# A change to a kernel

A Trainium2 kernel in Tile for eight cores. Each change is traced through the code before it is run; then its result is given, and at the end why.

## The inputs

From the reference program:

~~~python
D_MODEL = 1024
BATCH = 1
SEQ = 2048
DEPTH = 1
CHUNK = 64
N_LEFT_CHUNKS = 8
A_HEADS = 8
A_HEAD_DIM = 64
A_WIDTH = A_HEADS * A_HEAD_DIM
REL_CLIP = 128
R_HEADS = 8
R_KEY_DIM = 64
R_VAL_DIM = 128
R_QK_WIDTH = R_HEADS * R_KEY_DIM
R_V_WIDTH = R_HEADS * R_VAL_DIM
ROPE_BASE = 10000.0
NORM_EPS = 1e-6
GN_EPS = 1e-5
NEG_INF = -1e30
IN_SPLITS = (A_WIDTH, A_WIDTH, A_WIDTH, A_WIDTH, R_QK_WIDTH, R_QK_WIDTH, R_V_WIDTH, R_V_WIDTH, D_MODEL, D_MODEL)
IN_WIDTH = 4 * A_WIDTH + 2 * R_QK_WIDTH + 2 * R_V_WIDTH + 2 * D_MODEL
kernel_name = "hybrid_chunk_attn_retention_gated"
_drawn_inputs = setup_float32
def setup_float32(seed: int = 0) -> dict:
    key = jax.random.key(0)
    ks = jax.random.split(key, 10)
    x = jax.random.normal(ks[0], (BATCH, SEQ, D_MODEL), jnp.float32)
    norm_gain = 1.0 + 0.01 * jax.random.normal(ks[1], (DEPTH, D_MODEL), jnp.float32)
    w_in = jax.random.normal(ks[2], (DEPTH, D_MODEL, IN_WIDTH), jnp.float32) * D_MODEL ** -0.5
    rel_bias = 0.5 * jax.random.normal(ks[3], (DEPTH, A_HEADS, 2 * REL_CLIP + 1), jnp.float32)
    gn_gain = 1.0 + 0.01 * jax.random.normal(ks[4], (DEPTH, R_V_WIDTH), jnp.float32)
    w_out_attn = jax.random.normal(ks[5], (DEPTH, A_WIDTH, D_MODEL), jnp.float32) * A_WIDTH ** -0.5
    w_out_ret = jax.random.normal(ks[6], (DEPTH, R_V_WIDTH, D_MODEL), jnp.float32) * R_V_WIDTH ** -0.5
    w_out = jax.random.normal(ks[7], (DEPTH, D_MODEL, D_MODEL), jnp.float32) * D_MODEL ** -0.5
    final_gain = 1.0 + 0.01 * jax.random.normal(ks[8], (D_MODEL,), jnp.float32)
    return {"x": x, "norm_gain": norm_gain, "w_in": w_in, "rel_bias": rel_bias,
            "gn_gain": gn_gain, "w_out_attn": w_out_attn, "w_out_ret": w_out_ret,
            "w_out": w_out, "final_gain": final_gain}
def setup_float32(seed=0):
    import zlib
    import numpy as np
    out = dict(_drawn_inputs(seed))
    spreads = {}
    factors = {'norm_gain': 7.951, 'rel_bias': 5.108, 'gn_gain': 8.0, 'final_gain': 5.996}
    for name, (base, spread) in spreads.items():
        noise = np.random.default_rng([zlib.crc32(name.encode()), seed]).standard_normal(out[name].shape)
        drawn = base * np.exp(spread * noise) if base else spread * noise
        out[name] = __import__('jax').numpy.asarray(drawn.astype(out[name].dtype))
    for name, factor in factors.items():
        out[name] = (out[name] * factor).astype(out[name].dtype)
    return out
def setup_inputs():
    return {k: jnp.asarray(v).astype(jnp.bfloat16) for k, v in setup_float32(0).items()}
~~~

## The kernel

This version passes the check below.

~~~python
from contextlib import ExitStack
import ml_dtypes
import numpy as np
import concourse.bass as bass
import concourse.tile as tile
from concourse import mybir
from concourse.libnrt import PhysicalAddress
from concourse.replica_groups import get_dma_mask_from_physical, logical_to_physical_core_id
F32 = mybir.dt.float32
BF16 = mybir.dt.bfloat16
F16 = mybir.dt.float16
I32 = mybir.dt.int32
AF = mybir.ActivationFunctionType
ALU = mybir.AluOpType
AX = mybir.AxisListType
ENG = mybir.EngineType
BIG = 60000.0
GROUPS = [list(range(8))]
def input_shard_spec():
    return {"x": (None, ("core_a", "core_b", "hbm"), None)}
def _tables():
    h = np.arange(8, dtype=np.float64)
    lg = np.log1p(-np.exp2(-5.0 - h))
    krows = np.zeros((8, 7, 768), np.float32)
    for r in range(8):
        krows[r, 0, :max(0, 512 - 256 * r)] = -BIG
    krows[:, 1, 0:384] = 1.0
    krows[:, 2, 128:512] = 1.0
    krows[:, 3, 0:64] = BIG
    krows[:, 4, 128:192] = BIG
    krows[:, 5, 576:640] = BIG
    krows[:, 6, 704:768] = BIG
    qrows = np.zeros((7, 256), np.float32)
    qrows[0, :] = BIG
    qrows[3, 64:128] = -BIG
    qrows[4, 192:256] = -BIG
    qrows[5, 0:64] = -BIG
    qrows[6, 128:192] = -BIG
    qrows = qrows.reshape(7, 2, 128)[:, :, ::-1].reshape(7, 256)
    inv = np.power(10000.0, -np.arange(32, dtype=np.float64) / 32)
    ang = np.arange(2048, dtype=np.float64)[:, None] * inv[None]
    cos, sin = np.cos(ang), np.sin(ang)
    rot = np.concatenate([cos, cos, -sin, sin], axis=1)
    rot = rot.reshape(8, 2, 128, 128).transpose(0, 2, 1, 3).reshape(8, 128, 256)
    k = np.arange(128)[:, None]
    q = np.arange(128)[None, :]
    dmat = np.exp(np.abs(q - k)[:, None, :] * lg[None, :, None]) * 0.125
    dmat = dmat * ((k // 64) <= (q // 64))[:, None, :]
    j = np.arange(128)
    qd = np.zeros((128, 4, 128))
    g128 = np.zeros((128, 4))
    for pr in range(4):
        for half in range(2):
            hh = 2 * pr + half
            sl = slice(64 * half, 64 * half + 64)
            qd[sl, pr, :] = 0.125 * np.exp((j + 1.0) * lg[hh])[None]
            g128[sl, pr] = np.exp(128.0 * lg[hh])
    kd = np.exp((127.0 - j)[:, None] * lg[None, :])
    sw = np.zeros((8, 128, 7, 4))
    for r in range(8):
        for s in range(min(r, 7)):
            sw[r, :, s, :] = g128 ** (2 * (r - 1 - s))
    rep = lambda a: np.broadcast_to(a.reshape(1, 128, -1), (8, 128, a.size // 128))
    pair = np.concatenate([(k % n == q % n) / 1024.0 for n in (64, 32)], axis=1)
    blobf = np.concatenate([rot, rep(kd), rep(g128), sw.reshape(8, 128, 28)], axis=2)
    eye = np.eye(128)
    blobh = np.concatenate([2 * eye, eye[::-1], dmat.reshape(128, 1024), qd.reshape(128, 512)], axis=1)
    krows = np.broadcast_to(krows.reshape(8, 7, 3, 1, 256), (8, 7, 3, 8, 256)).reshape(8, 7, 6144)
    qrows = np.broadcast_to(qrows.reshape(7, 1, 256), (7, 8, 256)).reshape(7, 2048)
    return dict(
        krows=krows.astype(np.float16), qrows=qrows.astype(np.float16),
        blobf=np.ascontiguousarray(blobf.astype(np.float32)),
        blobh=blobh.astype(np.float16), pair=np.ascontiguousarray(pair.astype(np.float32)),
    )
def _peer(arm, rank):
    base = arm.logical - arm.logical % 8
    node = int(arm) // 128
    phys = logical_to_physical_core_id(base + rank, node % 4, trn_type="TRN2")
    return phys
def kernel(tc: tile.TileContext, ins: dict, outs: list) -> None:
    nc = tc.nc
    T = {n: nc.inline_tensor(a, name="tab_" + n) for n, a in _tables().items()}
    x, w_in = ins["x"], ins["w_in"]
    out = outs[0]
    pid = nc.partition_id()
    def mask_of(arm, rank):
        return get_dma_mask_from_physical(arm.pa.phys % 128, _peer(arm, rank) % 128)
    def inc_of(arm, rank):
        return bin(get_dma_mask_from_physical(_peer(arm, rank) % 128, arm.pa.phys % 128)).count("1")
    def send_to(cc, arm, rank, moves, sem):
        pa = PhysicalAddress.from_phys(_peer(arm, rank))
        dst_of = lambda dst: bass.Dst(dst, rid=arm.pa.rid, pnc=pa.pnc, write_sem=sem.sem)
        cc.remote_dma_fused([bass.RemoteDMATransfer(
            dma_engine_mask=mask_of(arm, rank), pieces=[([bass.Src(src)], [dst_of(dst)]) for dst, src in moves])])
    with ExitStack() as es:
        P = lambda n, b=1: es.enter_context(tc.tile_pool(name=n, bufs=b))
        const = P("const")
        wring = P("wring", 8)
        main = P("main")
        work = P("work", 2)
        one = P("one", 1)
        psA = es.enter_context(tc.psum_pool(name="psA", bufs=2))
        psT = es.enter_context(tc.psum_pool(name="psT", bufs=1))
        psS = es.enter_context(tc.psum_pool(name="psS", bufs=1))
        psP = es.enter_context(tc.psum_pool(name="psP", bufs=2))
        psO = es.enter_context(tc.psum_pool(name="psO", bufs=1))
        dram = es.enter_context(tc.tile_pool(name="dram", bufs=1, space=bass.MemoryType.DRAM))
        es.enter_context(tc.manual_schedule(engines={ENG.PE, ENG.SP}))
        pace = dram.tile([32, 2], BF16, name="pace")
        loaded = []
        def new_w(shape=(128, 8, 512), name="w"):
            if len(loaded) >= 2:
                n = len(loaded)
                nc.sync.dma_start(out=pace[n:n + 1, :], in_=loaded[n - 2])
            t = wring.tile(list(shape), BF16, name=name, tag="w")
            loaded.append(t[127:128, shape[1] - 1, shape[2] - 2:shape[2]])
            return t
        eps = const.tile([128, 1], F32, name="eps")
        nc.gpsimd.memset(eps[:], 1e-6)
        std = const.tile([128, 8], F32, name="std")
        nc.scalar.activation(std[:, 7:8], eps[:], AF.Sqrt)
        wz = work.tile([128, 512], F16, name="wz", tag="pP")
        nc.vector.memset(wz[:], 0.0)
        wps = psA.tile([128, 512], F32, name="wps", tag="mm")
        def warm(n, c=512):
            for _ in range(n):
                nc.tensor.matmul(wps[:, 0:c], lhsT=wz[:, 0:128], rhs=wz[:, 0:c], start=True, stop=True)
        ident = const.tile([128, 128], F16, name="ident")
        nc.gpsimd.memset(ident[:], 0.0)
        nc.gpsimd.affine_select(out=ident[:], in_=ident[:], compare_op=ALU.not_equal, fill=1.0, base=0, pattern=[[-1, 128]], channel_multiplier=1)
        ones = work.tile([128, 128], F16, name="ones", tag="t2")
        nc.gpsimd.memset(ones[:], 1.0)
        warm(5)
        def load_w(src, kt):
            t = new_w()
            nc.sync.dma_start(out=t[:, :kt, :], in_=src)
            return t
        def win(c0):
            return w_in[0, :, c0:c0 + 512].rearrange("(kt p) c -> p kt c", p=128)
        def load_win(c0):
            return load_w(win(c0), 8)
        xt = main.tile([128, 2, 1024], BF16, name="xt")
        gain8 = [const.tile([8, 128], BF16, name="gain8_%d" % i) for i in range(2)]
        rel = const.tile([8, 257], BF16, name="rel")
        blobf = const.tile([128, 296], F32, name="blobf")
        pairs = const.tile([128, 256], F32, name="pairs")
        blobh = const.tile([128, 1792], F16, name="blobh")
        Kaug = main.tile([128, 7182], F16, name="Kaug", tag="kaug")[0:71, 0:6144].rearrange("p (s h k) -> p s h k", s=3, h=8)
        Qaug = main.tile([71, 8, 256], F16, name="Qaug")
        nc.sync.dma_start(out=xt[:, 0, :], in_=x[0, 0:128, :])
        nc.sync.dma_start(out=gain8[0][:], in_=ins["norm_gain"][0, :].rearrange("(kt p) -> kt p", p=128))
        nc.sync.dma_start(out=xt[:, 1, :], in_=x[0, 128:256, :])
        nc.gpsimd.dma_start(out=gain8[1][:], in_=ins["gn_gain"][0, :].rearrange("(kt p) -> kt p", p=128))
        def load_parts(c0, n):
            w = new_w()
            for i in range(n):
                kts = slice(8 // n * i, 8 // n * (i + 1))
                nc.sync.dma_start(out=w[:, kts, :], in_=win(c0)[:, kts, :])
            return w
        wv = load_parts(1024, 4)
        nc.sync.dma_start(out=rel[:], in_=ins["rel_bias"][0, :, :])
        gain32 = const.tile([128, 16], F32, name="gain32")
        E = const.tile([8, 384], BF16, name="E")
        nc.gpsimd.tensor_copy(E[:, 0:128], rel[:, 256:257].to_broadcast([8, 128]))
        nc.gpsimd.tensor_copy(E[:, 128:384], rel[:, 256:0:-1])
        Eh = const.tile([8, 128], F16, name="Eh")
        nc.gpsimd.tensor_copy(Eh[:], E[:, 0:128])
        pg = psP.tile([128, 16], F32, name="pgain", tag="st")
        def gains(i):
            nc.tensor.matmul(pg[:, 8 * i:8 * i + 8], lhsT=gain8[i][:], rhs=ident[0:8, 0:8], start=True, stop=True, skip_group_check=True)
            nc.scalar.activation(gain32[:, 8 * i:8 * i + 8], pg[:, 8 * i:8 * i + 8], AF.Copy)
        wvr = [load_parts(3072, 4)]
        wk = load_parts(512, 2)
        wkr = load_win(2560)
        nc.sync.dma_start(out=blobf[:], in_=T["blobf"][bass.ds(pid, 1), :, :].rearrange("o p c -> p (o c)"))
        wvr.append(load_win(3584))
        Ed = dram.tile([8, 384], BF16, name="Ed")
        nc.sync.dma_start(out=Ed[:], in_=E[:])
        Ehd = dram.tile([8, 128], F16, name="Ehd")
        nc.sync.dma_start(out=Ehd[:], in_=Eh[:])
        wq = load_win(0)
        nc.sync.dma_start(out=Qaug[64:71, :, :].rearrange("p h q -> p (h q)"), in_=T["qrows"][:, :])
        nc.sync.dma_start(out=Kaug[64:71, :, :, :].rearrange("p s h k -> p (s h k)"), in_=T["krows"][bass.ds(pid, 1), :, :].rearrange("o p k -> p (o k)"))
        wqr = load_win(2048)
        wga = load_win(1536)
        for b in range(2):
            nc.sync.dma_start(out=Qaug[65 + b:66 + b, :, b * 128:(b + 1) * 128], in_=Ehd[:].unsqueeze(0))
        NB = const.tile([128, 8, 640], BF16, name="NB")
        nc.gpsimd.memset(NB[:, :, 0:384], 0.0)
        src = Ed[:, :]
        def load_NB(h0, h1):
            nc.sync.dma_start(out=NB[:, h0:h1, 384:640], in_=bass.AP(src.tensor, src.offset + 1 + 384 * h0, [[1, 128], [384, h1 - h0], [1, 256]]))
        load_NB(0, 2)
        wgr0 = load_win(4096)
        load_NB(2, 8)
        nc.sync.dma_start(out=blobh[:], in_=T["blobh"][:, :])
        nc.sync.dma_start(out=pairs[:], in_=T["pair"][:, :])
        rot = blobf[:, 0:256].rearrange("p (b c) -> p b c", b=2)
        kd = blobf[:, 256:264]
        g128 = blobf[:, 264:268]
        pair = {64: pairs[:, 0:128], 32: pairs[:, 128:256]}
        sw = blobf[:, 268:296].rearrange("p (s a) -> p s a", s=7)
        qd = blobh[:, 1280:1792].rearrange("p (a q) -> p a q", a=4)
        ident2 = blobh[:, 0:128]
        flip = blobh[:, 128:256]
        dmat = blobh[:, 256:1280].rearrange("p (h q) -> p h q", h=8)
        def rsqrt(dst, v, n):
            y = work.tile([128, 8], F32, name="rs_y")[:, :n]
            t = work.tile([128, 8], F32, name="rs_t")[:, :n]
            nc.vector.tensor_scalar(y.bitcast(I32), v.bitcast(I32), -0.5, float(0x5F3759DF), ALU.mult, ALU.add)
            for it in range(2):
                o = dst if it == 1 else y
                nc.vector.tensor_tensor(t, y, y, ALU.mult)
                nc.vector.scalar_tensor_tensor(t, t, -0.5, v, ALU.mult, ALU.mult)
                nc.vector.scalar_tensor_tensor(o, t, 1.5, y, ALU.add, ALU.mult)
        xT = main.tile([128, 8, 512], BF16, name="xT", tag="ct")[:, :, 0:256]
        hTs = [main.tile([128, 4, 256], F16, name="hT%d" % i) for i in range(2)]
        pts = [None, None]
        def hT(kt, lo=0, hi=256):
            return hTs[kt // 4][:, kt % 4, lo:hi]
        def transpose_x(b):
            bs = slice(b * 128, (b + 1) * 128)
            if b == 0:
                pts[b] = [psT.tile([128, 4, 128], F32, name="pt", tag="tr")[:], psO.tile([128, 4, 128], F32, name="pt", tag="o")[:]]
            else:
                pts[b] = [psA.tile([128, 4, 128], F32, name="pt", tag="mm")[:] for i in range(2)]
            for part in range(2):
                lo = 4 * part
                for kt in range(lo, lo + 4):
                    nc.tensor.matmul(pts[b][part][:, kt % 4, :], lhsT=xt[:, b, kt * 128:(kt + 1) * 128], rhs=ident[:], start=True, stop=True)
                if part == 1 and b == 0:
                    for kt in range(lo, lo + 4):
                        nc.scalar.activation(xT[:, kt, bs], pts[b][1][:, kt % 4, :], AF.Copy, scale=gain32[:, kt:kt + 1])
                else:
                    nc.vector.tensor_tensor(xT[:, lo:lo + 4, bs], pts[b][part], gain32[:, lo:lo + 4].unsqueeze(2).to_broadcast([128, 4, 128]), ALU.mult)
        rstd = const.tile([128, 2], F32, name="rstd")
        rhalf = const.tile([128, 2], F32, name="rhalf")
        dg = const.tile([128, 2, 128], F16, name="dg")
        rb = work.tile([128, 256], F32, name="rb", tag="t1")
        def norm():
            ss = work.tile([128, 2], F32, name="ss")
            junk = [work.tile([128, 1024], BF16, name="junk", tag="pP") for b in range(2)]
            nc.scalar.activation(junk[0][:], xt[:, 0, :], AF.Square, accum_out=ss[:, 0:1])
            nc.scalar.activation(junk[1][:], xt[:, 1, :], AF.Square, accum_out=ss[:, 1:2])
            nc.scalar.activation(std[:, 0:2], ss[:], AF.Sqrt, scale=1.0 / 1024, bias=eps[:])
            nc.vector.reciprocal(rstd[:], std[:, 0:2])
            for b in range(2):
                nc.vector.tensor_scalar(dg[:, b, :], ident[:], rstd[:, b:b + 1], None, ALU.mult)
            nc.vector.tensor_scalar(rhalf[:], rstd[:], 0.5, None, ALU.mult)
        def norm_T():
            pb = psP.tile([128, 256], F32, name="pb", tag="st")
            nc.tensor.matmul(pb[:], lhsT=ones[:], rhs=dg[:].rearrange("p b q -> p (b q)"), start=True, stop=True)
            nc.scalar.activation(rb[:], pb[:], AF.Copy)
            for b, kt in [(b, 4 * part + i) for part in range(2) for b in (1, 0) for i in range(4)]:
                bs = slice(b * 128, (b + 1) * 128)
                nc.vector.scalar_tensor_tensor(hTs[kt // 4][:, kt % 4, bs], pts[b][kt // 4][:, kt % 4, :], gain32[:, kt:kt + 1], rb[:, bs], ALU.mult, ALU.mult)
        Vwin = main.tile([128, 3, 2, 8, 64], F16, name="Vwin")
        def proj_tok(w, b, pool=psA, tag="mm"):
            ps = pool.tile([128, 512], F32, name="psp", tag=tag)
            for kt in range(8):
                nc.tensor.matmul(ps[:], lhsT=hT(kt, b * 128, (b + 1) * 128), rhs=w[:, kt, :], start=(kt == 0), stop=(kt == 7))
            return ps
        def proj_raw(w, ps, n, between=None):
            for i in range(n):
                if i == n - 1 and between:
                    between()
                for b in range(2):
                    for kt in range(8 // n * i, 8 // n * (i + 1)):
                        nc.tensor.matmul(ps[b], lhsT=xT[:, kt, b * 128:(b + 1) * 128], rhs=w[:, kt, :], start=(kt == 0), stop=(kt == 7))
        def proj_feat(w, m2):
            ps = psA.tile([128, 2, 256], F32, name="psf", tag="mm")
            for i in range(2):
                m = 2 * m2 + i
                for kt in range(8):
                    nc.tensor.matmul(ps[:, i, :], lhsT=w[:, kt, m * 128:(m + 1) * 128], rhs=hT(kt), start=(kt == 0), stop=(kt == 7))
            return ps
        with tc.manual_schedule(engines={ENG.Activation, ENG.DVE}), tc.high_priority():
            gains(0)
            transpose_x(0)
            transpose_x(1)
            norm()
            vt = psS.tile([128, 2, 512], F32, name="psp", tag="s")
            vps = [vt[:, b, :] for b in range(2)]
            proj_raw(wv, vps, 4, lambda: gains(1))
            norm_T()
            for b in range(2):
                nc.scalar.activation(Vwin[:, 2, b, :, :], vps[b].rearrange("p (h d) -> p h d", h=8), AF.Copy, scale=rhalf[:, b:b + 1])
        vr = main.tile([128, 2, 1024], F16, name="vr")
        vrps = [psP.tile([128, 512], F32, name="psp", tag="st")[:] for b in range(2)]
        proj_raw(wvr[0], vrps, 2)
        for b in range(2):
            nc.scalar.activation(vr[:, b, 0:512], vrps[b], AF.Copy, scale=rstd[:, b:b + 1])
        kps = [psA.tile([128, 2, 256], F32, name="psf", tag="mm") for m2 in range(2)]
        for kh in range(2):
            for m in range(4):
                for kt in range(4 * kh, 4 * kh + 4):
                    nc.tensor.matmul(kps[m // 2][:, m % 2, :], lhsT=wk[:, kt, m * 128:(m + 1) * 128], rhs=hT(kt), start=(kt == 0 and m % 2 == 0), stop=(kt == 7), skip_group_check=True)
        for m2 in range(2):
            ps = kps[m2]
            for half in range(2):
                sl = slice(64 * half, 64 * half + 64)
                nc.scalar.activation(Kaug[0:64, 2, 4 * m2 + half:4 * m2 + 4:2, :], ps[sl, :, :], AF.Copy)
        qk_tok = main.tile([128, 2, 2, 512], F16, name="qk_tok")
        def rope(ps, b, which):
            v = ps[:].rearrange("p (h d) -> p h d", h=8)
            t1 = work.tile([128, 8, 64], F32, name="t1", tag="t1")
            nc.vector.tensor_tensor(t1[:], v, rot[:, b, 0:64].unsqueeze(1).to_broadcast([128, 8, 64]), ALU.mult)
            t2 = work.tile([128, 8, 64], F32, name="t2", tag="t2")
            for hf in range(2):
                nc.vector.tensor_tensor(
                    t2[:, :, 32 * hf:32 * hf + 32], v[:, :, 32 - 32 * hf:64 - 32 * hf],
                    rot[:, b, 64 + 32 * hf:96 + 32 * hf].unsqueeze(1).to_broadcast([128, 8, 32]), ALU.mult)
            nc.gpsimd.tensor_tensor(
                qk_tok[:, b, which, :].rearrange("p (h d) -> p h d", h=8), t1[:], t2[:], ALU.add)
        for b in range(2):
            rope(proj_tok(wkr, b, psP, "st"), b, 1)
        kw = main.tile([128, 2, 512], F16, name="kw")
        for b in range(2):
            nc.vector.tensor_tensor(
                kw[:, b, :].rearrange("p (h d) -> p h d", h=8),
                qk_tok[:, b, 1, :].rearrange("p (h d) -> p h d", h=8),
                kd.unsqueeze(2).to_broadcast([128, 8, 64]), ALU.mult)
        for b in range(2):
            ps = proj_tok(wvr[1], b)
            nc.scalar.activation(vr[:, b, 512:1024], ps[:], AF.Copy)
        with tc.collective(replica_groups=GROUPS, shared_outs=[Kaug[0:64, 0:2, :, :], Vwin[:, 0:2, :, :, :]], sems=1, alternate_barrier_sems=True) as cc:
            (rv,) = cc.sems
            for arm in tc.SwitchCoreId([ENG.Pool], n=256):
                r = arm.logical % 8
                for d in (1, 2):
                    q = (r + d) % 8
                    moves = []
                    for t, flat in ((Vwin[:], "p b h d -> p (b h d)"), (Kaug[0:64, :, :, :], "p h k -> p (h k)")):
                        moves.append((t[:, 2 - d].rearrange(flat), t[:, 2].rearrange(flat)))
                    if bin(mask_of(arm, q)).count("1") == 16:
                        send_to(cc, arm, q, moves, rv)
                    else:
                        for move in moves:
                            send_to(cc, arm, q, [move], rv)
            cc.wait_inc(rv, 32, acquire=[Kaug[0:64, 0:2, :, :], Vwin[:, 0:2, :, :, :]])
        KV0 = main.tile([128, 4, 128], F32, name="KV0")
        Csend = main.tile([128, 4, 128], BF16, name="Csend")
        gK = main.tile([128, 4, 128], F32, name="gK", tag="gk")
        def q_feat(m2):
            ps = proj_feat(wq, m2)
            for half in range(2):
                sl = slice(64 * half, 64 * half + 64)
                nc.scalar.activation(
                    Qaug[0:64, 4 * m2 + half:4 * m2 + 4:2, :].rearrange("p h (b q) -> p h b q", b=2),
                    ps[sl, :, :].rearrange("p h (b q) -> p h b q", b=2)[:, :, :, ::-1], AF.Copy, scale=0.125)
        q_feat(0)
        for b in range(2):
            for p2 in range(2):
                pool, tag = (psP, "st") if b == 0 else ((psT, "tr"), (psO, "o"))[p2]
                ps = pool.tile([128, 2, 256], F32, name="pskv", tag=tag)
                ac = slice(2 * p2, 2 * p2 + 2)
                for i in range(2):
                    pr = 2 * p2 + i
                    nc.tensor.matmul(ps[:, i, :], lhsT=kw[:, b, pr * 128:(pr + 1) * 128], rhs=vr[:, b, pr * 256:(pr + 1) * 256], start=True, stop=True)
                for half in range(2):
                    sl = slice(64 * half, 64 * half + 64)
                    src = ps[sl, :, 128 * half:128 * half + 128]
                    if b == 0:
                        nc.scalar.activation(KV0[sl, ac, :], src, AF.Copy)
                    else:
                        nc.vector.tensor_tensor(Csend[sl, ac, :], gK[sl, ac, :], src, ALU.add)
                if b == 0:
                    nc.gpsimd.tensor_tensor(gK[:, ac, :], KV0[:, ac, :], g128[:, ac].unsqueeze(2).to_broadcast([128, 2, 128]), ALU.mult)
        Call_t = main.tile([128, 8, 512], BF16, name="Call", tag="ct")
        Call = Call_t[:]
        with tc.collective(replica_groups=GROUPS, shared_outs=[Call], sems=1) as cc:
            (rv,) = cc.sems
            inc = cc.remote_dma_broadcast_einops(Call, Csend[:].rearrange("p a e -> p (a e)"), remote_sem=rv, repeat="R p f -> S p R f")
            cc.wait_inc(rv, inc, acquire=[Call])
        q_feat(1)
        for b in range(2):
            rope(proj_tok(wqr, b), b, 0)
        gaT = main.tile([128, 4, 256], F16, name="gaT")
        gr = main.tile([128, 2, 1024], F16, name="gr")
        thms = {}
        def gate(ps, dst):
            th = work.tile([128, 512], F32, name="th", tag="th")
            nc.scalar.activation(th[:], ps, AF.Tanh, scale=0.5)
            nc.vector.scalar_tensor_tensor(dst, th[:], 1.0, ps, ALU.add, ALU.mult)
        def fillers():
            def steps(w, b, ps):
                for kt in range(8):
                    nc.tensor.matmul(ps[:], lhsT=hT(kt, b * 128, (b + 1) * 128), rhs=w[:, kt, :], start=(kt == 0), stop=(kt == 7))
                    yield
            def feat(w, m2, ps):
                for i in range(2):
                    m = 2 * m2 + i
                    for kt in range(8):
                        nc.tensor.matmul(ps[:, i, :], lhsT=w[:, kt, m * 128:(m + 1) * 128], rhs=hT(kt), start=(kt == 0), stop=(kt == 7))
                        if kt % 2:
                            yield
            for m2 in range(2):
                ps = psA.tile([128, 2, 256], F32, name="psf", tag="mm")
                yield from feat(wga, m2, ps)
                gate(ps[:].rearrange("p m q -> p (m q)"), gaT[:, 2 * m2:2 * m2 + 2, :].rearrange("p m q -> p (m q)"))
            for c in range(2):
                w = load_win(4608) if c else wgr0
                for b in range(2):
                    ps = psA.tile([128, 512], F32, name="psp", tag="mm")
                    yield from steps(w, b, ps)
                    gate(ps[:], gr[:, b, c * 512:(c + 1) * 512])
            thm = thms[0] = main.tile([128, 2, 8, 256], BF16, name="thm", tag="ct")
            for c, which in ((0, 0), (0, 1), (1, 0), (1, 1)):
                w = load_win(5120 + 1024 * which + 512 * c)
                for m2 in range(2):
                    ps = psA.tile([128, 2, 256], F32, name="psf", tag="mm")
                    yield from feat(w, m2, ps)
                    nc.scalar.activation(thm[:, which, 4 * c + 2 * m2:4 * c + 2 * m2 + 2, :], ps[:], AF.Tanh, scale=0.5)
        fgen = fillers()
        def fill(n):
            for _ in range(n):
                if next(fgen, "end") == "end":
                    return False
            return True
        go = [main.tile([128, 1536], F16, name="go%d" % b) for b in range(2)]
        recs, pPs, pTs, sums = {}, {}, {}, {}
        def at_S(b, h):
            sp = psS.tile([128, 1024], F32, name="sp", tag="s")
            q = Qaug[0:71, h, 128 * b:128 * b + 128]
            if b == 0:
                nc.tensor.matmul(sp[:, 0:512], lhsT=q, rhs=Kaug[0:71, 0:2, h, :], start=True, stop=True)
                nc.tensor.matmul(sp[:, 512:640], lhsT=q, rhs=Kaug[0:71, 2, h, 0:128], start=True, stop=True)
            else:
                nc.tensor.matmul(sp[:, 0:128], lhsT=q, rhs=Kaug[0:71, 0, h, 128:256], start=True, stop=True)
                nc.tensor.matmul(sp[:, 128:384], lhsT=q, rhs=Kaug[0:71, 1, h, :], start=False, stop=True, skip_group_check=True)
                nc.tensor.matmul(sp[:, 384:512], lhsT=q, rhs=Kaug[0:71, 2, h, 0:128], start=False, stop=True, skip_group_check=True)
                nc.tensor.matmul(sp[:, 512:640], lhsT=q, rhs=Kaug[0:71, 2, h, 128:256], start=True, stop=True)
            nm = work.tile([128, 1], F32, name="nm")
            ns = work.tile([128, 640], F32, name="ns")
            nc.vector.tensor_tensor_reduce(ns[:], sp[:, 0:640], NB[:, h, :], -1.0, 3.0e38, ALU.add, ALU.min, nm[:])
            sm = work.tile([128, 1], F32, name="sme")
            pP = pPs[b, h] = work.tile([128, 640], F16, name="pP", tag="pP")
            nc.scalar.activation(pP[:], ns[:], AF.Exp, scale=-1.0, bias=nm[:], accum_out=sm[:])
            rec = recs[b, h] = work.tile([128, 1], F32, name="rec", bufs=4)
            nc.vector.reciprocal(rec[:], sm[:])
            sums[8 * b + h] = sm
        def at_T(b, h):
            tp = psP.tile([128, 5, 128], F16, name="tp", tag="st")
            for kb in range(5):
                nc.tensor.transpose(tp[:, kb, :], pPs[b, h][:, kb * 128:(kb + 1) * 128], ident[:])
            pT = pTs[b, h] = work.tile([128, 5, 128], F16, name="pT", tag="pT")
            if h % 2:
                nc.vector.tensor_copy(pT[:], tp[:])
            else:
                nc.scalar.activation(pT[:], tp[:], AF.Copy)
        def at_O(b, h):
            op = psO.tile([128, 64], F32, name="op", tag="o")
            for kb in range(5):
                nc.tensor.matmul(op[:], lhsT=pTs[b, h][:, kb, :], rhs=Vwin[:, (b + kb) // 2, (b + kb) % 2, h, :], start=(kb == 0), stop=(kb == 4))
            hs = slice(64 * h, 64 * h + 64)
            nc.vector.tensor_scalar(go[b][:, hs], op[:], recs[b, h][:], None, ALU.mult)
        St = main.tile([128, 2, 4, 2, 128], BF16, name="St")
        qbd = main.tile([128, 2, 4, 2, 128], F16, name="qbd")
        nc.gpsimd.memset(St[:], 0.0)
        nc.gpsimd.memset(qbd[:], 0.0)
        acc = main.tile([128, 4, 128], F32, name="acc", tag="gk")
        for s in range(7):
            dst = acc if s == 0 else work.tile([128, 4, 128], F32, name="sacc", tag="t1")
            nc.gpsimd.tensor_tensor(dst[:], Call[:, s, :].rearrange("p (a e) -> p a e", a=4), sw[:, s, :].unsqueeze(2).to_broadcast([128, 4, 128]), ALU.mult)
            if s:
                nc.gpsimd.tensor_tensor(acc[:], acc[:], dst[:], ALU.add)
        for half in range(2):
            sl = slice(64 * half, 64 * half + 64)
            nc.gpsimd.tensor_copy(St[sl, 0, :, half, :], acc[sl, :, :])
            t = work.tile([128, 4, 128], F32, name="st1", tag="t1")
            nc.gpsimd.tensor_tensor(t[sl, :, :], acc[sl, :, :], g128[sl, :].unsqueeze(2).to_broadcast([64, 4, 128]), ALU.mult)
            nc.gpsimd.tensor_tensor(St[sl, 1, :, half, :], t[sl, :, :], KV0[sl, :, :], ALU.add)
        def retention(b):
            tq = psT.tile([128, 8, 128], F16, name="tq", tag="tr")
            for w in range(2):
                for pr in range(4):
                    nc.tensor.transpose(tq[:, 4 * w + pr, :], qk_tok[:, b, w, pr * 128:(pr + 1) * 128], ident[:])
            kT = one.tile([128, 4, 128], F16, name="kT")
            nc.scalar.activation(kT[:], tq[:, 4:8, :], AF.Copy)
            for half in range(2):
                sl = slice(64 * half, 64 * half + 64)
                nc.scalar.activation(qbd[sl, b, :, half, :], tq[sl, 0:4, :], AF.Copy)
            qwT = one.tile([128, 4, 128], F16, name="qwT")
            nc.vector.tensor_tensor(qwT[:], tq[:, 0:4, :], qd, ALU.mult)
            yield
            prs = []
            for hg in range(2):
                sp = psP.tile([128, 4, 128], F32, name="rs", tag="st")
                for i in range(2):
                    pr = 2 * hg + i
                    nc.tensor.matmul(sp[:, 2 * i:2 * i + 2, :], lhsT=kT[:, pr, :], rhs=qbd[:, b, pr, :, :], start=True, stop=True)
                pr_ = work.tile([128, 4, 128], F16, name="pr_")
                nc.vector.tensor_tensor(pr_[:], sp[:], dmat[:, 4 * hg:4 * hg + 4, :], ALU.mult)
                prs.append(pr_)
                yield
            for hg in range(2):
                op = psT.tile([128, 4, 128], F32, name="ro", tag="tr")
                for i in range(2):
                    pr = 2 * hg + i
                    nc.tensor.matmul(op[:, 2 * i:2 * i + 2, :], lhsT=qwT[:, pr, :], rhs=St[:, b, pr, :, :], start=(i == 0), stop=False, skip_group_check=True)
                for i in range(4):
                    h = 4 * hg + i
                    nc.tensor.matmul(op[:, i, :], lhsT=prs[hg][:, i, :], rhs=vr[:, b, h * 128:(h + 1) * 128], start=False, stop=True, skip_group_check=True)
                oc = work.tile([128, 4, 128], F32, name="oc", tag="t2")
                nc.scalar.activation(oc[:], op[:], AF.Copy)
                st6 = work.tile([128, 4, 6], F32, name="st6")
                mv = work.tile([128, 4, 2], F32, name="mv")
                for i in range(4):
                    nc.vector.bn_stats(st6[:, i, :], oc[:, i, :])
                for i in range(4):
                    nc.vector.bn_aggr(mv[:, i, :], st6[:, i, :])
                vv = work.tile([128, 4], F32, name="vv")
                nc.vector.tensor_scalar(vv[:], mv[:, :, 1], 4.0, 4e-5, ALU.mult, ALU.add)
                rs = work.tile([128, 4], F32, name="rsd")
                rsqrt(rs[:], vv[:], 4)
                nb = work.tile([128, 4], F32, name="nb")
                nc.vector.scalar_tensor_tensor(nb[:], mv[:, :, 0], -1.0, rs[:], ALU.mult, ALU.mult)
                orn = work.tile([128, 4, 128], F16, name="orn")
                for i in range(4):
                    nc.gpsimd.tensor_scalar(orn[:, i, :], oc[:, i, :], rs[:, i:i + 1], nb[:, i:i + 1], ALU.mult, ALU.add)
                nc.gpsimd.tensor_tensor(
                    go[b][:, 512 + 512 * hg:1024 + 512 * hg], orn[:].rearrange("p h e -> p (h e)"),
                    gr[:, b, 512 * hg:512 * hg + 512], ALU.mult)
                yield
        goT = [one.tile([128, 12, 128], F16, name="goT%d" % b) for b in range(2)]
        mT = [None, None]
        outw = {}
        def load_out():
            nc.sync.dma_start(out=fg[:], in_=ins["final_gain"][:].partition_broadcast(128))
            for c in range(2):
                nc.sync.dma_start(out=fg2[64 * c:64 * c + 64, :], in_=ins["final_gain"][512 * c:512 * c + 512].partition_broadcast(64))
            for c in range(4):
                nc.sync.dma_start(out=fg4[32 * c:32 * c + 32, :], in_=ins["final_gain"][256 * c:256 * c + 256].partition_broadcast(32))
            nc.gpsimd.tensor_scalar(fg2[:], fg2[:], 0.5, None, ALU.mult)
            nc.gpsimd.tensor_scalar(fg4[:], fg4[:], 0.5, None, ALU.mult)
            woa_t = new_w((128, 4, 1024), "woa")
            nc.sync.dma_start(out=woa_t[:], in_=ins["w_out_attn"][0, :, :].rearrange("(kt p) c -> p kt c", p=128))
            outw["a"] = [woa_t[:, :, c * 512:(c + 1) * 512] for c in range(2)]
            outw["r"] = [load_w(ins["w_out_ret"][0, :, c * 512:(c + 1) * 512].rearrange("(kt p) c -> p kt c", p=128), 8) for c in range(2)]
            outw["o"] = [load_w(ins["w_out"][0, :, c * 512:(c + 1) * 512].rearrange("(kt p) c -> p kt c", p=128), 8) for c in range(2)]
        fg = const.tile([128, 1024], BF16, name="fg")
        fg2 = const.tile([128, 512], BF16, name="fg2")
        fg4 = const.tile([128, 256], BF16, name="fg4")
        outr = out[0, :, :].rearrange("(r b p) d -> b p r d", r=8, b=2)
        def go_T(b, part):
            pool, tag = ((psO, "o"), (psT, "tr"), (psP, "st"))[part]
            pt = pool.tile([128, 4, 128], F16 if part else F32, name="pg", tag=tag)
            for i in range(4):
                gs = go[b][:, (4 * part + i) * 128:(4 * part + i + 1) * 128]
                if part == 0:
                    nc.tensor.matmul(pt[:, i, :], lhsT=gs, rhs=flip, start=True, stop=True)
                else:
                    nc.tensor.transpose(pt[:, i, :], gs, ident[:])
            if part == 0:
                nc.vector.tensor_tensor(goT[b][:, 0:4, :], pt[:], gaT[:, :, 128 * b:128 * b + 128], ALU.mult)
            elif part == 1:
                nc.vector.tensor_tensor(goT[b][:, 4:8, :], pt[:], gain32[:, 8:12].unsqueeze(2).to_broadcast([128, 4, 128]), ALU.mult)
            else:
                for i in range(4):
                    nc.scalar.activation(goT[b][:, 8 + i, :], pt[:, i, :], AF.Copy, scale=gain32[:, 12 + i:13 + i])
        def branch(b, c, t0=0, n=128, between=None):
            if mT[b] is None:
                mT[b] = one.tile([128, 8, 128], F16, name="mT%d" % b)
            pa = psA.tile([128, 4, n], F32, name="pa", tag="mm")
            pool, tag = (psA, "mm") if (b, c) == (0, 1) else (psP, "st")
            pr = pool.tile([128, 4, n], F32, name="prr", tag=tag)
            for ps, lo, nk, w in ((pa, 0, 4, outw["a"][c]), (pr, 4, 8, outw["r"][c])):
                if between and ps is pr:
                    between()
                for f in range(4):
                    for kt in range(nk):
                        nc.tensor.matmul(ps[:, f, :], lhsT=w[:, kt, f * 128:(f + 1) * 128], rhs=goT[b][:, lo + kt, t0:t0 + n], start=(kt == 0), stop=(kt == nk - 1))
            th = thms[0][:, :, 4 * c:4 * c + 4, b * 128 + t0:b * 128 + t0 + n]
            ta = work.tile([128, 4, n], F16, name="ta", tag="ta", bufs=1)
            nc.vector.scalar_tensor_tensor(ta[:], th[:, 0], 1.0, pa[:], ALU.add, ALU.mult)
            tr = work.tile([128, 4, n], F16, name="trr", tag="trr", bufs=1)
            nc.vector.scalar_tensor_tensor(tr[:], th[:, 1], 1.0, pr[:], ALU.add, ALU.mult)
            nc.vector.tensor_tensor(mT[b][:, 4 * c:4 * c + 4, t0:t0 + n], ta[:], tr[:], ALU.add)
        yfs, s2s, pys, yAs = {}, {}, {}, {}
        def wout0(c, half):
            if half == 0:
                pys[c] = psA.tile([128, 512], F32, name="py", tag="mm")
            py = pys[c]
            for kt in range(4 * half, 4 * half + 4):
                nc.tensor.matmul(py[:], lhsT=mT[0][:, kt, :], rhs=outw["o"][c][:, kt, :], start=(kt == 0), stop=(kt == 7))
            if half == 0:
                return
            if c == 0:
                s2s[0] = work.tile([128, 2], F32, name="s2")
                yfs[0] = [work.tile([128, 512], F32, name="yf", tag=t) for t in ("t1", "t2")]
            cs = slice(c * 512, (c + 1) * 512)
            jk = work.tile([128, 512], BF16, name="jk", tag="pT")
            y = work.tile([128, 512], F32, name="y", tag="th")
            nc.vector.scalar_tensor_tensor(y[:], py[:], 0.5, xt[:, 0, cs], ALU.mult, ALU.add)
            nc.scalar.activation(jk[:], y[:], AF.Square, accum_out=s2s[0][:, c:c + 1])
            nc.gpsimd.tensor_tensor(yfs[0][c][:], y[:], fg[:, cs], ALU.mult)
            sm = s2s[0][:, 0:1]
            if c == 0:
                nc.vector.tensor_scalar(sm, sm, 1.0 / 1024, 1e-6, ALU.mult, ALU.add)
            else:
                sd = std[:, 2:3]
                nc.scalar.activation(sd, s2s[0][:, 1:2], AF.Sqrt, scale=1.0 / 1024, bias=sm)
                rf = work.tile([128, 1], F32, name="rf")
                nc.vector.reciprocal(rf[:], sd)
                orow = one.tile([128, 1024], BF16, name="orow")
                nc.scalar.activation(orow[:, 0:512], yfs[0][0][:], AF.Copy, scale=rf[:])
                nc.vector.tensor_scalar(orow[:, 512:1024], yfs[0][1][:], rf[:], None, ALU.mult)
                return orow
        PIECES = ((0, 64), (64, 32), (96, 32))
        s4 = const.tile([128, 4], F32, name="s4")
        epsc = const.tile([128, 2], F32, name="epsc")
        nc.gpsimd.memset(epsc[:, 0:1], 512e-6)
        nc.gpsimd.memset(epsc[:, 1:2], 256e-6)
        m2 = [const.tile([128, 8 * n], BF16, name="m2_%d" % i) for i, (t0, n) in enumerate(PIECES)]
        vps = []
        def parts(n, out, lhsT, rhs, start, stop):
            for c in range(128 // n):
                nc.tensor.matmul(out[n * c:n * c + n, :], lhsT=lhsT(c), rhs=rhs(c), start=start, stop=stop, tile_position=(0, n * c))
        def mean_sq(p, rhs, start, stop, whole=False):
            n = PIECES[p][1]
            if whole:
                nc.tensor.matmul(vps[p], lhsT=pair[n], rhs=rhs, start=start, stop=stop)
            else:
                parts(n, vps[p], lambda c: pair[n][:, n * c:n * c + n], lambda c: rhs, start, stop)
        def cols(p, a, c):
            w = 8 * PIECES[p][1]
            return w * c + 256 * a, w * c + 256 * a + 256
        def wout1_x(p):
            if p == 0:
                vt = psS.tile([128, 1024], F32, name="vps", tag="s")
                vps.extend([vt[:, 0:1], vt[:, 512:513], vt[:, 64:65]])
            t0, n = PIECES[p]
            for a in range(n // 32):
                pool, tag = ((psT, "tr"), (psO, "o"))[a] if p == 0 else (psA, "mm")
                py = pys[p, a] = pool.tile([128, 256], F32, name="py", tag=tag)
                parts(n, py, lambda c: ident2[:, t0:t0 + n], lambda c: xt[:, 1, slice(*cols(p, a, c))], True, False)
            mean_sq(p, epsc[:, 0:1] if n == 64 else epsc[:, 1:2], True, False)
        def wout1(p, a, between=None):
            t0, n = PIECES[p]
            py = pys[p, a]
            for kt in range(8):
                def wo(c):
                    lo = cols(p, a, c)[0]
                    return outw["o"][lo // 512][:, kt, lo % 512:lo % 512 + 256]
                parts(n, py, lambda c: mT[1][:, kt, t0:t0 + n], wo, False, kt == 7)
                if between and kt == 5:
                    between()
            jk = work.tile([128, 256], BF16, name="jk", tag="pT")
            if a == 0 and n == 64:
                yA = yAs[p] = work.tile([128, 256], F32, name="yA", tag="t1")
                nc.vector.tensor_tensor(yA[:], py[:], fg2[:, 0:256], ALU.mult)
            nc.scalar.activation(jk[:], py[:], AF.Square, scale=0.5, accum_out=s4[:, p + (a or p > 0):p + (a or p > 0) + 1])
        def norm1(p, whole=False):
            n = PIECES[p][1]
            sd = std[:, 3 + p:4 + p]
            if n == 64:
                mean_sq(p, s4[:, 0:1], False, False, whole)
            mean_sq(p, s4[:, p + 1:p + 2], False, True, whole)
            nc.scalar.activation(sd, vps[p], AF.Sqrt)
            nc.vector.reciprocal(sd, sd)
            if n == 64:
                nc.scalar.activation(m2[p][:, 0:256], yAs[p][:], AF.Copy, scale=sd)
                nc.vector.scalar_tensor_tensor(m2[p][:, 256:512], pys[p, 1][:], sd, fg2[:, 256:512], ALU.mult, ALU.mult)
            else:
                nc.vector.scalar_tensor_tensor(m2[p][:], pys[p, 0][:], sd, fg4[:], ALU.mult, ALU.mult)
        RANKS = (1, 2, 4, 3, 5, 6, 7)
        def gather0(cc, sems, orow, og):
            for arm in tc.SwitchCoreId([ENG.Pool, ENG.SP], n=256):
                r = arm.logical % 8
                if r == 0:
                    cc.wait_entry_barrier(synchronizes=shared)
                    nc.sync.dma_start(out=outr[0][:, 0, :], in_=orow[:])
                    for q in RANKS:
                        cc.wait_inc(sems[q - 1], inc_of(arm, q), acquire=[og[q // 4][:, q % 4, :]])
                        nc.sync.dma_start(out=outr[0][:, q, :], in_=og[q // 4][:, q % 4, :])
                else:
                    send_to(cc, arm, 0, [(og[r // 4][:, r % 4, :], orow[:])], sems[r - 1])
        def send1(cc, sems, p):
            t0, n = PIECES[p]
            for arm in tc.SwitchCoreId([ENG.Pool], n=256):
                r = arm.logical % 8
                if r:
                    w = 8 * n
                    send_to(cc, arm, 0, [(og1[t0:t0 + n, r - 1, w * c:w * c + w], m2[p][n * c:n * c + n, :]) for c in range(128 // n)], sems[r - 1])
        out1 = out[0, :, :].rearrange("(r b t) d -> b t r d", r=8, b=2)[1]
        def gather1(cc, sems, groups):
            for arm in tc.SwitchCoreId([ENG.Pool, ENG.SP], n=256):
                if arm.logical % 8:
                    continue
                for p, r0, r1 in groups:
                    t0, n = PIECES[p]
                    dst = out1[t0:t0 + n, r0:r1, :]
                    if r0 == 0:
                        nc.sync.dma_start(out=dst[:, 0, :].rearrange("t (c d) -> c t d", d=8 * n), in_=m2[p][:])
                        continue
                    for q in range(r0, r1):
                        cc.wait_inc(sems[p][q - 1], inc_of(arm, q), acquire=[og1[t0:t0 + n, q - 1, :]])
                    nc.sync.dma_start(out=dst, in_=og1[t0:t0 + n, r0 - 1:r1 - 1, :])
        ret = [retention(0), retention(1)]
        heads = [(b, h) for b in range(2) for h in range(8)]
        pieces = {t: 0 for t in (4, 5, 6, 8, 9)} | {t: 1 for t in (10, 11, 12, 13, 14)}
        for t in range(16):
            at_S(*heads[t])
            fill(3)
            if t == 13:
                go_T(0, 0)
            if t >= 1:
                at_T(*heads[t - 1])
            fill(5 if t == 0 else 2)
            if t in pieces:
                next(ret[pieces[t]], None)
            if t >= 2:
                at_O(*heads[t - 2])
            fill(2)
            if t == 12:
                go_T(0, 1)
            if t == 13:
                go_T(0, 2)
        next(ret[1], None)
        load_out()
        og0 = [wring.tile([128, 4, 1024], BF16, name="og", tag="w") for c in range(2)]
        og1 = main.tile([128, 7, 1024], BF16, name="og1", tag="kaug")
        while fill(4):
            pass
        shared = [t[:] for t in og0] + [og1[:]]
        with tc.collective(replica_groups=GROUPS, shared_outs=shared, sems=28, alternate_barrier_sems=True) as cc:
            nc.scalar.activation(std[:, 7:8], sums[15][:], AF.Sqrt)
            branch(0, 0)
            at_T(*heads[15])
            at_O(*heads[14])
            branch(0, 1)
            at_O(*heads[15])
            go_T(1, 1)
            go_T(1, 2)
            wout0(0, 0)
            go_T(1, 0)
            wout0(1, 0)
            wout0(0, 1)
            o0 = wout0(1, 1)
            gather0(cc, cc.sems[0:7], o0, og0)
            branch(1, 0, 0, 64)
            branch(1, 1, 0, 64)
            branch(1, 0, 64, 64)
            wout1_x(0)
            wout1(0, 0)
            wout1(0, 1)
            branch(1, 1, 64, 64, lambda: norm1(0, whole=True))
            send1(cc, cc.sems[7:14], 0)
            wout1_x(1)
            wout1_x(2)
            wout1(1, 0)
            wout1(2, 0, lambda: norm1(1))
            send1(cc, cc.sems[14:21], 1)
            norm1(2)
            send1(cc, cc.sems[21:28], 2)
            gather1(cc, [cc.sems[7 * i:7 * i + 7] for i in (1, 2, 3)], [
                (0, 0, 1), (0, 1, 2), (0, 4, 6), (0, 2, 4), (0, 6, 8), (1, 0, 1), (1, 1, 6), (1, 6, 8), (2, 0, 1), (2, 1, 6), (2, 6, 8)])
~~~

## The check

Each version is built for the chip and then run in the instruction-level simulator with its race detector on. The run must end, and the outputs must be finite and agree with the reference within bounds. A version can fail by a data race, a semaphore race, a deadlock, NaN or inf, wrong values, a read of memory that it has not written, or a refusal by the build. The simulator fills memory that was never written with NaN and refuses most reads of bytes that still belong to an earlier tile. Tile gives a tile its slot at its first write; tiles of one tag take their slots in the order in which the code first writes them, while other ready work may be reordered; a deadlock over slots is found when the kernel is built.

## Change 1, to the kernel above

~~~diff
--- before.py
+++ after.py
@@ -179,9 +179,9 @@
         Ehd = dram.tile([8, 128], F16, name="Ehd")
         nc.sync.dma_start(out=Ehd[:], in_=Eh[:])
         wq = load_win(0)
+        wqr = load_win(2048)
         nc.sync.dma_start(out=Qaug[64:71, :, :].rearrange("p h q -> p (h q)"), in_=T["qrows"][:, :])
         nc.sync.dma_start(out=Kaug[64:71, :, :, :].rearrange("p s h k -> p (s h k)"), in_=T["krows"][bass.ds(pid, 1), :, :].rearrange("o p k -> p (o k)"))
-        wqr = load_win(2048)
         wga = load_win(1536)
         for b in range(2):
             nc.sync.dma_start(out=Qaug[65 + b:66 + b, :, b * 128:(b + 1) * 128], in_=Ehd[:].unsqueeze(0))
@@ -459,11 +459,19 @@
         nc.gpsimd.memset(St[:], 0.0)
         nc.gpsimd.memset(qbd[:], 0.0)
         acc = main.tile([128, 4, 128], F32, name="acc", tag="gk")
+        C4 = Call.rearrange("p s (a e) -> p s a e", a=4)
         for s in range(7):
-            dst = acc if s == 0 else work.tile([128, 4, 128], F32, name="sacc", tag="t1")
-            nc.gpsimd.tensor_tensor(dst[:], Call[:, s, :].rearrange("p (a e) -> p a e", a=4), sw[:, s, :].unsqueeze(2).to_broadcast([128, 4, 128]), ALU.mult)
+            for a in range(3):
+                if s == 0:
+                    nc.vector.tensor_scalar(acc[:, a, :], C4[:, s, a, :], sw[:, s, a:a + 1], None, ALU.mult)
+                else:
+                    nc.vector.scalar_tensor_tensor(acc[:, a, :], C4[:, s, a, :], sw[:, s, a:a + 1], acc[:, a, :], ALU.mult, ALU.add)
+            dst = acc[:, 3, :]
             if s:
-                nc.gpsimd.tensor_tensor(acc[:], acc[:], dst[:], ALU.add)
+                dst = work.tile([128, 128], F32, name="sacc")[:]
+            nc.gpsimd.tensor_tensor(dst, C4[:, s, 3, :], sw[:, s, 3:4].to_broadcast([128, 128]), ALU.mult)
+            if s:
+                nc.gpsimd.tensor_tensor(acc[:, 3, :], acc[:, 3, :], dst, ALU.add)
         for half in range(2):
             sl = slice(64 * half, 64 * half + 64)
             nc.gpsimd.tensor_copy(St[sl, 0, :, half, :], acc[sl, :, :])
@@ -691,7 +699,7 @@
                     t0, n = PIECES[p]
                     dst = out1[t0:t0 + n, r0:r1, :]
                     if r0 == 0:
-                        nc.sync.dma_start(out=dst[:, 0, :].rearrange("t (c d) -> c t d", d=8 * n), in_=m2[p][:])
+                        (nc.gpsimd if p else nc.sync).dma_start(out=dst[:, 0, :].rearrange("t (c d) -> c t d", d=8 * n), in_=m2[p][:])
                         continue
                     for q in range(r0, r1):
                         cc.wait_inc(sems[p][q - 1], inc_of(arm, q), acquire=[og1[t0:t0 + n, q - 1, :]])
@@ -754,4 +762,4 @@
             norm1(2)
             send1(cc, cc.sems[21:28], 2)
             gather1(cc, [cc.sems[7 * i:7 * i + 7] for i in (1, 2, 3)], [
-                (0, 0, 1), (0, 1, 2), (0, 4, 6), (0, 2, 4), (0, 6, 8), (1, 0, 1), (1, 1, 6), (1, 6, 8), (2, 0, 1), (2, 1, 6), (2, 6, 8)])
+                (0, 0, 1), (0, 1, 2), (0, 4, 6), (0, 2, 4), (0, 6, 8), (1, 0, 1), (1, 1, 8), (2, 0, 1), (2, 1, 8)])
~~~

### Trace

1. Hunks in order.
 (a) `wqr = load_win(2048)` moves ahead of the `Qaug[64:71]` and `Kaug[64:71]` loads. It touches the SP queue, tag "w" and `pace` rows.
 (b) The state sum over `Call` is split. Columns `a` = 0..2 go to VectorE with `sw[:, s, a:a+1]`. Column 3 stays on GpSimd with a [128,128] F32 `sacc`, which no longer carries `tag="t1"`.
 (c) In `gather1`, the local store of `m2[p]` goes to `nc.gpsimd` for p = 1, 2.
 (d) The groups (1,1,6),(1,6,8) and (2,1,6),(2,6,8) become (1,1,8) and (2,1,8).

2. Hunk (a). The order of `new_w` calls is wv 0, wvr[0] 1, wk 2, wkr 3, wvr[1] 4, wq 5, wqr 6, wga 7, wgr0 8, both before and after. Only small loads slide behind wqr. For n = 6 the call issues `nc.sync.dma_start(out=pace[6:7, :], in_=loaded[4])`, which needs the wvr[1] load, already issued on SP. Tags 0..7 take the eight slots of `wring`; wgr0 takes the first reused slot, after wv is read by `proj_raw(wv, ...)`. Can that read depend on the delayed loads? `proj_raw(wv)` needs wv and xT; wv and the `xt` and `gain8` that xT is computed from are all loaded earlier, so no cycle arises. The pace row for wqr holds up the Qaug and Kaug rows for a time, but wvr[1]'s completion depends on none of them. `at_S` still reads Qaug and Kaug long after.

3. Hunk (b), values. `Call` is [128, 8, 512], so C4 is [128, 8, 4, 128]; `C4[:, s, a, :]` is [128,128] BF16 and `sw[:, s, a:a+1]` is [128,1] F32. For s = 0, a = 0..2 write acc = C·sw, and column 3 is written by GpSimd straight into `acc[:, 3, :]`. For s = 3, VectorE computes (C·sw)+acc in one instruction, and GpSimd writes `sacc` then adds it to column 3. s = 6 is the same. All four columns are therefore initialised at s = 0 and receive seven terms, as before. `sw[:, s, 3:4].to_broadcast([128, 128])` matches the 128-wide output.

4. Hunk (b), ordering. Do VectorE and GpSimd touch the same bytes of acc? Columns 0..2 occupy bytes 0..1535 and column 3 bytes 1536..2047 of each partition, which are disjoint. The later `nc.gpsimd.tensor_copy(St[...], acc[sl, :, :])` reads all of them, and Tile places a wait on both writers. Slot "gk" passes from `gK` to `acc`; gK's last readers are the `Csend` additions, issued earlier and not dependent on acc. The read of `Call` follows `cc.wait_inc(rv, inc, acquire=[Call])`. The scalar and both inputs start at partition 0, so the quadrant hazard is absent.

5. Hunk (b), space. Question: what does dropping `tag="t1"` cost? The tile was inside "t1" slots of 2048 B. Its tag is now its own name, with the two buffers of `work`: 2 × 512 = 1024 B per partition. The sum in bytes, with 32 B padding, follows.
 - const: eps 32, std 32, ident 256, gain8 512, rel 544, blobf 1184, pairs 1024, blobh 3584, gain32 64, E 768, Eh 256, NB 10240, rstd 32, rhalf 32, dg 512, fg 2048, fg2 1024, fg4 512, s4 32, epsc 32, m2 2048. Total 24768.
 - wring: 8 × 8192 = 65536.
 - main: xt 4096, kaug 14368, Qaug 4096, ct 8192, hT 4096, Vwin 6144, vr 4096, qk_tok 4096, kw 2048, KV0 2048, Csend 1024, gk 2048, gaT 2048, gr 4096, go 6144, St 4096, qbd 4096. Total 76832.
 - work before: pP, t1, t2, th 4 × 4096 = 16384; ns 5120; pT 2560; pr_ 2048; orn 2048; ta and trr 2048; rec 128; st6 192; ss, rs_y, rs_t, nm, sme, mv, vv, rsd, nb, s2, rf 11 × 64 = 704. Total 31232.
 - one: kT 1024, qwT 1024, goT 6144, mT 4096, orow 2048. Total 14336.

6. Before the change: 24768 + 65536 + 76832 + 31232 + 14336 = 212704. The Trainium skill's SBUF page gives 224 KiB per partition, less 16 KiB of DMA-descriptor scratch, about 208 KiB = 212992. The passing code leaves 288 B. After the change the total is 213728, over by 736 B.

7. Could the padding decide it? Without any padding, const saves 146, kaug 4 and the small work tiles 472, that is 622 B, giving 213106, still 114 B over. Can a slot be shared? `t1` is named elsewhere by an explicit tag, and all pools stay open to the end of the `ExitStack`, so nothing returns space to `work`. Only a scratch reserve smaller than 16 KiB would make room. The kernel issues GpSimd DMAs, which use that scratch; the page words the figure as approximate, so some doubt stays.

8. Hunk (c). `m2[1]` and `m2[2]` are SBUF BF16 and so is the output side if it has the same dtype; a plain GpSimd DMA is legal. The arm lists ENG.Pool and ENG.SP, so Pool is present in it. The m2 writers are VectorE instructions in `norm1`, tracked by Tile. Destination rows are r = 0's own, disjoint from the other stores.

9. Hunk (d). For (1,1,8), q = 1..7 wait on `sems[1][0..6]`, each once, then one DMA moves `og1[64:96, 0:7, :]` into `dst` = `out1[64:96, 1:8, :]`; both are [32, 7, 1024]. Previously q = 1..5 and 6..7 were waited on separately; the same seven waits remain. Piece 2 does the same on `og1[96:128, 0:7, :]`. Every row is still stored once.

10. Weighing. Order, values and waits hold in all four hunks. The fault is the new "sacc" tag: 1024 B against 288 B of room, certain on every schedule because it is met at allocation. The forecast is a refusal by the build for lack of SBUF space; the residual chance of passing rests on the exact usable limit.

Verdict before the run: the build refuses it (chance of passing: 20 in 100).

### Result

The version was refused by the build.

~~~text
ValueError: Not enough space for pool "one" with 14 kb per partition, max_allocated=0 in MemoryType.SB. There was 13.125 kb per partition left
Pool allocated at kernel.py:113
~~~

## Trying a fix

Step 5 found this fault. Pool "one" asks for 14336 B and 13440 B are left: 896 B short, where step 6 reckoned 736. Without the 1024 B of the "sacc" tag 128 B stay free. A repair that adds no slots is enough; the `tag="t1"` that the change dropped supplies that.

~~~diff
--- before.py
+++ after.py
@@ -469,5 +469,5 @@
             dst = acc[:, 3, :]
             if s:
-                dst = work.tile([128, 128], F32, name="sacc")[:]
+                dst = work.tile([128, 128], F32, name="sacc", tag="t1")[:]
             nc.gpsimd.tensor_tensor(dst, C4[:, s, 3, :], sw[:, s, 3:4].to_broadcast([128, 128]), ALU.mult)
             if s:
~~~

The 512 B tile fits a 2048 B slot of "t1", so 14464 B are left for the 14336 B of "one". The six "sacc" tiles take the places they had in the tag's order, after the tiles of `rope` and before `st1`, each freed by its GpSimd add, so no slot cycle is added. The remaining risk is a fault that the refusal hid, most likely in the GpSimd stores of `m2` or the seven-wait gathers; it is small. Chance of passing: 84 in 100.

The patched version passed the check.

The run confirms that with `tag="t1"` back the pools fit and the whole kernel passes; the patched version was not run on a chip. The patch cures the fault for the check. It gives up only the separate scratch slots, so `sacc` shares two slots with its `t1` neighbours again, and it keeps the split sum. Hunks (a), (c) and (d) passed only together with it, so no run proves any of them alone.

## Why change 1 failed

By Tile's default-tag rule, a tile without an explicit tag takes its variable or given name as its tag, and each tag gets all of its pool's buffers unless the tile gives its own `bufs=`. Before the change the scratch borrowed a slot that `rb`, `t1` and `yA` already paid for, so it cost nothing. SBUF pools are reserved in the order const, wring, main, work, one, which is why growth in `work` is reported at `one`, the last SBUF pool.

On a chip. The build refuses this version, so no program exists and nothing reaches a chip.

The trace in hindsight. The forecast was right. Step 5 decided it by pricing the new tag, and its pool totals recount exactly. Step 6 is false in two figures: "leaves 288 B" should be 128 B, and "over by 736 B" should be 896 B. The same limit makes two later figures false: step 7's "still 114 B over" should be 274 B (213106 against 212832), and step 10's "288 B of room" should be 128 B. The four pools before `one` take 199392 B after the change; with the 13440 B left, 212832 B are usable, 160 B below the 212992 taken from the skill page's approximate 208 KiB. The printed code does not show where those 160 B go. The result settles step 7's doubt about a smaller scratch reserve: the usable space is less than assumed, not more. The patched version passed, so the trace's finding that order, values and waits hold in all four hunks agrees with the run.

To carry over. When a tile leaves a shared `tag` for one of its own, price the new tag as its buffers × padded bytes, less whatever the old tag's slots shrink by, against the space that all the open pools of that memory leave free. Treat the skill page's roughly 208 KiB as an upper figure, since here 160 B less was usable.
